# A change to a kernel

A Trainium2 kernel in raw Bass. Each change is traced through the code before it is run; then its result is given, and at the end why.

## The inputs

From the reference program:

~~~python
D_MODEL = 1024
BATCH = 1
SEQ = 128
DEPTH = 2
DEC_BATCH = 1
DEC_SEQ = 512
PAST_LEN = 256
GRID_W = 64
HEAD_DIM = 64
MIX_W = D_MODEL
H_A = 6
A_W = H_A * HEAD_DIM
H_B = 6
KV_B = 2
B_W = H_B * HEAD_DIM
H_C = 4
DIFF_HD = 32
C_W = H_C * 2 * DIFF_HD
CONV_W = 3
CHUNK = 64
Q_BLOCK = 128
ROPE_THETA = 10000.0
D_FF = 2816
N_EXP = 8
TOP_K = 2
D_FF_E = 1408
N_DENSE = (DEPTH + 1) // 2
N_MOE = DEPTH // 2
EPS = 1e-6
SPLIT_SIZES = (3 * A_W, A_W, 2 * H_A, 2 * H_A, B_W, KV_B * HEAD_DIM, KV_B * HEAD_DIM, C_W, C_W, C_W)
IN_COLS = 3 * A_W + A_W + 4 * H_A + B_W + 2 * KV_B * HEAD_DIM + 3 * C_W
kernel_name = 'hymba_deltanet_gqa_diff_dit_step'
~~~

The reference program's inputs, by name, type and shape:

~~~text
x_prompt: float32 [1, 128, 1024]
x_sample: float32 [1, 512, 1024]
state_delta: float32 [1, 2, 2, 6, 64, 64]
cache_gqa_k: float32 [1, 2, 256, 2, 64]
cache_gqa_v: float32 [1, 2, 256, 2, 64]
cache_diff_k: float32 [1, 2, 256, 4, 2, 32]
cache_diff_v: float32 [1, 2, 256, 4, 64]
c: float32 [1, 1024]
c_ctx: float32 [1024]
ada_w: float32 [2, 1024, 6144]
ada_b: float32 [2, 6144]
norm_mix: float32 [2, 1024]
norm_ffn: float32 [2, 1024]
w_in: float32 [2, 1024, 2968]
conv_w: float32 [2, 3, 1152]
dn_a_log: float32 [2, 2, 6]
dn_dt_bias: float32 [2, 2, 6]
dn_norm: float32 [2, 64]
gqa_q_norm: float32 [2, 64]
gqa_k_norm: float32 [2, 64]
diff_lambda: float32 [2, 4, 32]
diff_norm: float32 [2, 64]
w_out: float32 [2, 1024, 1024]
ffn_w_gu: float32 [1, 1024, 5632]
ffn_w_down: float32 [1, 2816, 1024]
moe_router: float32 [1, 1024, 8]
moe_w_gu: float32 [1, 8, 1024, 2816]
moe_w_down: float32 [1, 8, 1408, 1024]
final_norm: float32 [1024]
~~~

## The kernel

This version passes the check below. Parts that the changes do not touch are left out, as marked.

~~~python
import math
from contextlib import ExitStack, contextmanager
import numpy as np
import concourse.bass as bass
from concourse import mybir
# ... lines 6 to 11 stand in the diff
P = 128
D = 1024
KC = D // P
T = 640
NT = T // P
DEPTH = 2
HD = 64
HA = 6
# ... lines 20 to 22 left out
TM = IN_COLS - FM
Z0, BE0, AR0, QB0, KB0, VB0, QC0, KCC0, VC0 = 0, 384, 396, 408, 792, 920, 1048, 1304, 1560
TMT = TM // 4
PAST = 256
HB, KVB = 6, 2
HC, DHC = 4, 32
# ... lines 29 to 34 stand in the diff
C_ID, C_ONE, C_U, C_SL, C_LV = 0, 1, 2, 4, 6
NCONST = C_LV + 2 * NLEV
KEYS = P + PAST + 4 * P
# ... lines 38 to 47 stand in the diff
    sems = {n: nc.alloc_semaphore(f"{n}_{at}") for n in names.split()}
    with nc.Block() as block:
        yield block, sems
    nc.clear_and_free_semaphores(list(sems.values()))
    nc.all_engine_barrier()
def bcast_mid(ap, n):
    return ap.unsqueeze(1).to_broadcast([ap.shape[0], n, ap.shape[1]])
def bcast_last(ap, n):
    return ap.unsqueeze(2).to_broadcast([ap.shape[0], ap.shape[1], n])
class Kernel:
    def __init__(self, nc, i, o, ctx):
        self.nc, self.i, self.o = nc, i, o
        def sb(name, shape, dt=F32):
            return ctx.enter_context(nc.sbuf_tensor(name, shape, dt))
        self.ps = ctx.enter_context(nc.psum_tensor("ps", [P, 8, 512], F32))
        self.xT = sb("xT", [P, KC, T])
        self.hT = sb("hT", [P, KC, T])
        self.cst = sb("cst", [P, NCONST, P])
        self.cols = sb("cols", [P, 112 + 94])
# ... lines 67 to 72 stand in the diff
        return self.cst[:, n, :]
    def prologue(self):
        nc, i, ps = self.nc, self.i, self.ps
        NW = 24
        SL = 4
        with ExitStack() as scope:
            def sb(name, shape, dt=F32):
                return scope.enter_context(nc.sbuf_tensor(name, shape, dt))
            xin = sb("xin", [P, NT, D])
            rows = sb("rows", [P, 2, P])
            wr = sb("ada_ring", [P, SL, KC, 512])
            names = "consts_in x_in rows_in row_turned cols_out cond x_turned x_out mod_mm mod_out chain " + \
                " ".join(f"w_in{s}" for s in range(SL))
            with stage(nc, names) as (block, s):
                @block.sync
                def _(sp):
                    sp.dma_start(self.cst[:], i["consts"]).then_inc(s["consts_in"], 16)
                    for r0, n, src, half in (
                            (0, 96, i["ada_b"].rearrange("l (c p) -> (l c) p", p=P), 0),
                            (96, 8, i["c_ctx"].rearrange("(c p) -> c p", p=P), 0),
# ... lines 93 to 97 left out
                        sp.dma_start(rows[r0:r0 + n, half, :], src).then_inc(s["rows_in"], 16)
                    sp.dma_start(xin[:, 0, :], i["x_prompt"][0]).then_inc(s["x_in"], 16)
                    sp.dma_start(xin[:, 1:NT, :], i["x_sample"][0].rearrange("(t p) d -> p t d", p=P)
                                 ).then_inc(s["x_in"], 16)
                    for n in range(NW):
                        if n >= SL:
                            sp.wait_ge(s["mod_mm"], n - SL + 1)
                        l, j = divmod(n, 12)
                        sp.dma_start(wr[:, n % SL], i["ada_w"][l].rearrange("(c p) n -> p c n", p=P)
                                     [:, :, j * 512:(j + 1) * 512]).then_inc(s[f"w_in{n % SL}"], 16)
                @block.tensor
                def _(pe):
                    pe.wait_ge(s["consts_in"], 16)
                    pe.wait_ge(s["rows_in"], 7 * 16)
                    for half, n in ((0, 112), (1, 94)):
                        pe.transpose(ps[:, half, 0:n], rows[0:n, half, :], self.ident[0:n, 0:n]
                                     ).then_inc(s["row_turned"], 1)
                    pe.wait_ge(s["x_in"], 32)
                    for t in range(NT):
                        for g in range(2):
                            n = 2 * t + g
                            if n >= 4:
                                pe.wait_ge(s["x_out"], n - 3)
# ... lines 121 to 123 left out
                            mm.then_inc(s["x_turned"], 1)
                    pe.wait_ge(s["cond"], 1)
                    for n in range(NW):
                        pe.wait_ge(s[f"w_in{n % SL}"], 16 * (n // SL + 1))
# ... lines 128 to 132 left out
                        mm.then_inc(s["mod_mm"], 1)
                @block.scalar
                def _(act):
                    act.wait_ge(s["cols_out"], 2)
                    act.activation(self.condT[:].rearrange("p k s -> p s k"),
                                   self.cols[:, 96:112].rearrange("p (s k) -> p s k", s=2),
                                   ACT.Silu).then_inc(s["cond"], 1)
# ... lines 140 to 143 left out
                    dve.tensor_copy(self.cols[:, 0:112], ps[:, 0, 0:112]).then_inc(s["cols_out"], 1)
                    dve.tensor_copy(self.cols[:, 112:206], ps[:, 1, 0:94]).then_inc(s["cols_out"], 1)
# ... lines 146 to 164 left out
    def norm(self, mul, add):
        nc, ps, xT, hT = self.nc, self.ps, self.xT, self.hT
# ... lines 167 to 171 left out
                def _(act):
                    for k in range(0, KC, 2):
                        act.activation(sq[:, k], xT[:, k], ACT.Square).then_inc(s["squared"], 1)
                    act.wait_ge(s["ms"], 2)
                    act.activation(rstd[:], rstd[:], ACT.Sqrt).then_inc(s["root"], 1)
                    for k in range(KC):
                        act.wait_ge(s["scaled"], KC + k + 1)
                        for j, (a, b) in enumerate(STREAMS):
                            act.activation(hT[:, k, a:b], sq[:, k, a:b], ACT.Identity, scale=mul(k, j),
                                           bias=add(k, j) if add else 0.0).then_inc(s["moved"], 1)
# ... lines 182 to 184 left out
                        dve.tensor_tensor(sq[:, k], xT[:, k], xT[:, k], ALU.mult).then_inc(s["scaled"], 1)
# ... lines 186 to 195 left out
                        dve.tensor_tensor(sq[:, k], xT[:, k], rstd[:], ALU.mult).then_inc(s["scaled"], 1)
                @block.tensor
                def _(pe):
                    for k in range(KC):
                        if k % 2:
                            pe.wait_ge(s["scaled"], k // 2 + 1)
                        else:
                            pe.wait_ge(s["squared"], k // 2 + 1)
                        for j, (a, b) in enumerate(STREAMS):
                            mm = pe.matmul(ps[:, j, 0:b - a], self.ones, sq[:, k, a:b],
                                           start=(k == 0), stop=(k == KC - 1))
                    mm.then_inc(s["summed"], 1)
    def mixer(self, l):
        nc, i, ps = self.nc, self.i, self.ps
        with ExitStack() as scope:
            def sb(name, shape, dt=F32):
                return scope.enter_context(nc.sbuf_tensor(f"{name}_{l}", shape, dt))
# ... lines 213 to 228 left out
    def in_proj(self, l):
        nc, i, ps, tm = self.nc, self.i, self.ps, self.tm
        w = i["w_in"][l].rearrange("(c p) n -> p c n", p=P)
        SL = 3
# ... lines 233 to 235 left out
        with ExitStack() as scope:
            def sb(name, shape, dt=F32):
                return scope.enter_context(nc.sbuf_tensor(f"{name}_{l}", shape, dt))
# ... lines 239 to 247 left out
                def _(sp):
                    for n, (kind, c0, width) in enumerate(tiles):
                        m = n - SL
                        if m >= 0:
                            if m < 3:
                                sp.wait_ge(s["fm_mm"], 3 * (m + 1))
                            else:
                                sp.wait_ge(s["tm_mm"], NT * (m - 2))
                        sp.dma_start(view(n), w[:, :, c0:c0 + width]).then_inc(s[f"w_in{n % SL}"], 16)
                @block.gpsimd
                def _(pool):
                    pool.memset(pad[:, :, 0:1], 0.0).then_inc(s["padded"], 1)
                    pool.memset(pad[:, :, 129:131], 0.0).then_inc(s["padded"], 1)
                    pool.memset(pad[:, :, PADW - 1:PADW], 0.0).then_inc(s["padded"], 1)
# ... lines 262 to 341 left out
    def delta_prep(self, l):
        nc, i, ps, tm, qkv, bg = self.nc, self.i, self.ps, self.tm, self.qkv, self.bg
        with ExitStack() as scope:
            def sb(name, shape, dt=F32):
                return scope.enter_context(nc.sbuf_tensor(f"{name}_{l}", shape, dt))
# ... lines 347 to 354 left out
                def _(sp):
                    for j, name in enumerate(("dn_a_log", "dn_dt_bias")):
                        sp.dma_start(ab[:, j], i[name][l].partition_broadcast(P)).then_inc(s["par_in"], 16)
# ... lines 358 to 434 left out
    def delta_scan(self, l):
        nc, i, ps, qkv, bg = self.nc, self.i, self.ps, self.qkv, self.bg
        kqT, eg = self.kqT, self.eg
        W = HA * P
        with ExitStack() as scope:
            def sb(name, shape, dt=F32):
                return scope.enter_context(nc.sbuf_tensor(f"{name}_{l}", shape, dt))
            XT = sb("XT", [P, NT, 2, HA, P])
            AT = sb("AT", [P, NT, 2, HA, P])
            with ExitStack() as inner:
                def sbi(name, shape, dt=F32):
                    return inner.enter_context(nc.sbuf_tensor(f"{name}_{l}", shape, dt))
# ... lines 447 to 567 left out
            S = sb("S", [P, 2, 2, 3, HD])
# ... lines 569 to 579 left out
            with stage(nc, names) as (block, s):
# ... lines 581 to 593 left out
                def _(pool):
                    pool.memset(S[:, 0], 0.0).then_inc(s["s_zero"], 1)
                    for n, (st, t, d) in enumerate(steps):
                        pool.tensor_tensor(kd[d][:, t], qkv[:, t, HA:2 * HA, :], bcast_last(eg[:, 1, d, t, :], HD),
                                           ALU.mult).then_inc(s["kd"], 1)
# ... lines 599 to 642 left out
                def _(dve):
# ... lines 644 to 651 left out
                    for n0 in range(0, len(steps), 2):
# ... lines 653 to 671 left out
                        for n in (n0, n0 + 1):
# ... lines 673 to 675 left out
                            if n < 2:
                                first = d == 0
                            else:
                                first = n0 < 6
# ... lines 680 to 692 left out
    def attn_prep_and_attend(self, l):
        nc, i, ps, tm, mixed = self.nc, self.i, self.ps, self.tm, self.mixed
        lam_init = 0.8 - 0.6 * math.exp(-0.3 * l)
        with ExitStack() as scope:
            def sb(name, shape, dt=F32):
                return scope.enter_context(nc.sbuf_tensor(f"{name}_{l}", shape, dt))
# ... lines 699 to 706 left out
            with ExitStack() as inner:
                def sbi(name, shape, dt=F32):
                    return inner.enter_context(nc.sbuf_tensor(f"{name}_{l}", shape, dt))
# ... lines 710 to 724 left out
                with stage(nc, names) as (block, s):
# ... lines 726 to 821 left out
                    def _(pe):
# ... lines 823 to 829 left out
                        for t in range(NT):
# ... lines 831 to 842 left out
                            mm.then_inc(s["turned"], 1)
            NP = 4
            pr = sb("probs", [P, NP, 768])
# ... lines 846 to 860 left out
            def values(t, kt, kind, h):
                c0 = (h // 3) * HD if kind == "B" else h * HD
                base = VB0 if kind == "B" else VC0
                if t == 0:
                    return tm[:, 0, base + c0:base + c0 + HD]
# ... lines 866 to 872 stand in the diff
                        kind, t, h, mp = maps[m]
                        if m >= 2:
                            pe.wait_ge(s["probs"], m - 1)
                        k0, k1 = keys(t)
                        if kind == "B":
# ... lines 878 to 886 left out
                        mm.then_inc(s["scores"], 1)
                    def finish(u):
                        kind, t, h, ms = units[u]
                        n = nkeys(t) // P
                        pe.wait_ge(s["a_done"], u + 1)
                        if u >= 1:
                            pe.wait_ge(s["p_out"], u)
# ... lines 894 to 896 left out
                        mm.then_inc(s["pturn"], 1)
                    def weigh(u):
                        kind, t, h, ms = units[u]
                        n = nkeys(t) // P
                        pe.wait_ge(s["p_out"], u + 1)
# ... lines 902 to 917 left out
                def _(dve):
                    chain = Chain(dve, s["chain"])
                    def smax(m):
                        kind, t, h, mp = maps[m]
                        n = nkeys(t)
                        scale = HD ** -0.5 if kind == "B" else DHC ** -0.5
                        dve.wait_ge(s["scores"], m + 1)
                        sc = ps[:, 2 * (m % 2):2 * (m % 2) + 2, :].rearrange("p b n -> p (b n)")[:, 0:n]
                        dve.tensor_reduce(st[:, m % 8, 0:1], sc, AX.X, ALU.max).then_inc(s["smax"], 1)
                        dve.wait_ge(s["smax"], m + 1)
                        dve.tensor_scalar(st[:, m % 8, 1:2], st[:, m % 8, 0:1], -scale, None, ALU.mult).then_inc(s["nmax"], 1)
                    def combine(u):
# ... lines 930 to 948 left out
                            dve.tensor_copy(oC[:, t, h], ps[:, 6 + u % 2, 0:HD]).then_inc(s["o_out"], 1)
# ... lines 950 to 960 left out
                def _(act):
                    def probs(m, u):
                        kind, t, h, mp = maps[m]
                        n = nkeys(t)
                        scale = HD ** -0.5 if kind == "B" else DHC ** -0.5
# ... lines 966 to 1001 left out
                def _(act):
                    act.wait_ge(s["ms"], 1)
                    act.activation(dr[:], dr[:], ACT.Sqrt).then_inc(s["root"], 1)
                    for n in range(0, 2 * NT, 2):
                        self.mix_out(act.copy, act, s, n)
# ... lines 1007 to 1017 left out
    def mix_out(self, copy, eng, s, n):
        t, g = divmod(n, 2)
        eng.wait_ge(s["turned"], n + 1)
        copy(self.hT[:, 4 * g:4 * g + 4, t * P:(t + 1) * P],
             self.ps[:, n % 8, :].rearrange("p (c q) -> p c q", c=4)).then_inc(s["dve_out" if g else "act_out"], 1)
    def out_proj(self, l):
        nc, i, ps = self.nc, self.i, self.ps
        with ExitStack() as scope:
            w = scope.enter_context(nc.sbuf_tensor(f"w_out_{l}", [P, KC, D], F32))
            with stage(nc, "w0 w1 w2 w3 mm added") as (block, s):
                @block.sync
                def _(sp):
                    for q in range(4):
                        sp.dma_start(w[:, :, q * 256:(q + 1) * 256], i["w_out"][l].rearrange("(c p) n -> p c n", p=P)
                                     [:, :, q * 256:(q + 1) * 256]).then_inc(s[f"w{q}"], 16)
                @block.tensor
                def _(pe):
                    for m in range(KC):
                        pe.wait_ge(s[f"w{m // 2}"], 16)
                        if m >= 4:
                            pe.wait_ge(s["added"], 2 * (m - 3))
                        for k in range(KC):
                            for j, (a, b) in enumerate(STREAMS):
                                mm = pe.matmul(ps[:, 2 * (m % 4) + j, 0:b - a], w[:, k, m * P:(m + 1) * P], self.hT[:, k, a:b],
                                               start=(k == 0), stop=(k == KC - 1))
                        mm.then_inc(s["mm"], 1)
                @block.vector
                def _(dve):
                    for m in range(KC):
                        dve.wait_ge(s["mm"], m + 1)
                        for j, (a, b) in enumerate(STREAMS):
# ... lines 1049 to 1070 stand in the diff
                    sp.dma_start(io[:], i["iota"].partition_broadcast(P)).then_inc(s["io"], 16)
                @block.tensor
                def _(pe):
                    pe.wait_ge(s["w_in"], 16)
                    for t in range(NT):
                        for k in range(KC):
# ... lines 1077 to 1090 stand in the diff
                    dve.wait_ge(s["mm"], 1)
# ... lines 1092 to 1112 stand in the diff
        with ExitStack() as scope:
            def sb(name, shape, dt=F32):
                return scope.enter_context(nc.sbuf_tensor(f"{name}_{l}", shape, dt))
            wg = sb("w_gu_ring", [P, FC, 2, KC, P])
            wd = sb("w_dn_ring", [P, 4, FC, P])
            act_t = sb("act", [P, FC, T])
            names = "gu silu prod dn added chain gb gbo " + " ".join(f"g{j}" for j in range(FC)) + \
                " " + " ".join(f"d{j}" for j in range(4))
            gb = sb("gate_bc", [P, T]) if gT is not None else None
            sel = sb("sel", [NE, NE, P]) if gT is not None else None
            if gT is not None:
                names += " sel"
            with stage(nc, names) as (block, s):
                @block.sync
                def _(sp):
                    if gT is not None:
                        sp.dma_start(sel[:], i["sel"]).then_inc(s["sel"], 16)
                    def load(e, j):
                        for half in range(2):
                            sp.dma_start(wg[:, j, half], w_gu(e, half, j)).then_inc(s[f"g{j}"], 16)
# ... lines 1133 to 1138 left out
                    with sp.Fori(1, n_exp) as e:
                        for j in range(FC):
                            sp.wait_ge(s["gu"], e * FC - FC + j + 1)
# ... lines 1142 to 1208 left out
                def _(dve):
                    def body(e):
# ... lines 1211 to 1215 left out
                        for j in range(FC):
                            for q, (a, b) in enumerate(STREAMS):
                                dve.wait_ge(s["silu"], (e * FC + j) * 2 + q + 1)
                                y = act_t[:, j, a:b]
                                ins = dve.tensor_tensor(y, y, ps[:, 4 * (j % 2) + 2 + q, 0:b - a], ALU.mult)
                                if gT is not None:
                                    ins.then_inc(s["chain"], 1)
                                    dve.wait_ge(s["chain"], (e * FC + j) * 2 + q + 1)
                                    ins = dve.tensor_tensor(y, y, gb[:, a:b], ALU.mult)
# ... lines 1225 to 1235 left out
    def store(self):
        nc, ps = self.nc, self.ps
        with ExitStack() as scope:
            y = scope.enter_context(nc.sbuf_tensor("y_out", [P, NT, D], F32))
            with stage(nc, "turned out_act out_dve stored") as (block, s):
                @block.tensor
                def _(pe):
                    for n in range(2 * NT):
                        t, g = divmod(n, 2)
                        if n >= 8:
                            pe.wait_ge(s["out_dve" if g else "out_act"], t - 3)
                        for c in range(4):
                            mm = pe.transpose(ps[:, n % 8, c * P:(c + 1) * P], self.hT[:, 4 * g + c, t * P:(t + 1) * P], self.ident)
                        mm.then_inc(s["turned"], 1)
                @block.scalar
                def _(act):
                    for t in range(NT):
                        act.wait_ge(s["turned"], 2 * t + 1)
                        act.copy(y[:, t, 0:512], ps[:, (2 * t) % 8, :]).then_inc(s["out_act"], 1)
                @block.vector
                def _(dve):
                    for t in range(NT):
                        dve.wait_ge(s["turned"], 2 * t + 2)
                        dve.tensor_copy(y[:, t, 512:D], ps[:, (2 * t + 1) % 8, :]).then_inc(s["out_dve"], 1)
                @block.sync
                def _(sp):
                    for t in range(NT):
                        sp.wait_ge(s["out_act"], t + 1)
                        sp.wait_ge(s["out_dve"], t + 1)
                        dst = self.o["yp"][0] if t == 0 else self.o["ys"][0, (t - 1) * P:t * P, :]
                        sp.dma_start(dst, y[:, t]).then_inc(s["stored"], 16)
                    sp.wait_ge(s["stored"], 16 * NT)
def build_program(nc, i, o, stop=None):
    with ExitStack() as ctx:
        k = Kernel(nc, i, o, ctx)
        k.prologue()
        for l in range(DEPTH):
            k.norm(lambda c, j: k.amul[:, l, 0, c, j:j + 1], lambda c, j: k.mod[:, l, 0, c, j:j + 1])
            k.mixer(l)
            k.norm(lambda c, j: k.amul[:, l, 1, c, j:j + 1], lambda c, j: k.mod[:, l, 3, c, j:j + 1])
            if l == 0:
                w1 = i["ffn_w_gu"][0].rearrange("(c p) (h e j n) -> p h e j c n", p=P, h=2, e=2, n=P)
# ... lines 1278 to 1288 stand in the diff
    a = np.arange(P)
    r, c = a[:, None], a[None, :]
    t = [r == c, np.ones((P, P)), r <= c, r >= c, r > c, r < c]
    for d in range(2):
        j, i_ = r, c
        for lev in range(NLEV):
# ... lines 1295 to 1299 left out
    pos = np.arange(4 * P)
    row, col = (pos // 64).astype(np.float32), (pos % 64).astype(np.float32)
    parts = []
    for hd in (HD, DHC):
        nf = hd // 4
        inv = np.float32(10000.0) ** (-np.arange(nf, dtype=np.float32) / np.float32(nf))
        ang = np.stack([row[:, None] * inv, col[:, None] * inv], axis=1)
        cs, sn = np.cos(ang), np.sin(ang)
        parts.append(np.stack([cs, cs], axis=2).reshape(4 * P, hd))
        parts.append(np.stack([-sn, sn], axis=2).reshape(4 * P, hd))
    rope = np.concatenate(parts, axis=1).astype(np.float32).reshape(4, P, 192).transpose(1, 0, 2)
    sel = np.zeros((NE, NE, P), np.float32)
# ... lines 1312 to 1318 stand in the diff
        "moe_w_gu", "moe_w_down", "final_norm"]
_OUTS = {"yp": (1, P, D), "ys": (1, 4 * P, D), "state": (1, DEPTH, 2, HA, HD, HD), "gk": (1, DEPTH, P, KVB, HD),
         "gv": (1, DEPTH, P, KVB, HD), "dk": (1, DEPTH, P, HC, 2, DHC), "dv": (1, DEPTH, P, HC, HD)}
def kernel(**inputs):
    import concourse.bacc as bacc
    from concourse.bass_utils import run_bass_kernel_spmd
    nc = bacc.Bacc("TRN2", target_bir_lowering=False, num_devices=1)
    arrays, ins, outs = {}, {}, {}
    given = {n: np.ascontiguousarray(inputs[n]) for n in _INS}
    given.update(shape_constants())
    for name, a in given.items():
        arrays[f"in_{name}"] = a
        ins[name] = nc.dram_tensor(f"in_{name}", a.shape, mybir.dt.from_np(a.dtype), kind="ExternalInput").ap()
    for name, shape in _OUTS.items():
        outs[name] = nc.dram_tensor(f"out_{name}", shape, F32, kind="ExternalOutput").ap()
# ... lines 1334 to 1336 left out
~~~

## The check

Each version is built for the chip and then run in the instruction-level simulator with its race detector on. The run must end, and the outputs must be finite and agree with the reference within bounds. A version can fail by a data race, a semaphore race, a deadlock, NaN or inf, wrong values, a read of memory that it has not written, or a refusal by the build. The simulator fills memory that was never written with NaN and refuses most reads of bytes that still belong to an earlier tile.

## Change 1, to the kernel above

~~~diff
--- before.py
+++ after.py
@@ -6,6 +6,7 @@
 F32 = mybir.dt.float32
 I32 = mybir.dt.int32
 U32 = mybir.dt.uint32
+F32R = mybir.dt.float32r
 ACT = mybir.ActivationFunctionType
 ALU = mybir.AluOpType
 AX = mybir.AxisListType
@@ -29,6 +30,8 @@
 DFF = 1408
 FC = DFF // P
 NE = 8
+BLK = 256
+RMAX = 2 * T // BLK + NE - 1
 EPS = 1e-6
 STREAMS = ((0, P), (P, T))
 NLEV = 7
@@ -38,10 +41,11 @@
 class Chain:
     def __init__(self, eng, sem):
         self.eng, self.sem, self.n = eng, sem, 0
-    def __call__(self, ins):
+    def __call__(self, ins, wait=True):
         self.n += 1
         ins.then_inc(self.sem, 1)
-        self.eng.wait_ge(self.sem, self.n)
+        if wait:
+            self.eng.wait_ge(self.sem, self.n)
 @contextmanager
 def stage(nc, names):
     at = nc.next_id()
@@ -67,6 +71,8 @@
         self.condT = sb("condT", [P, KC, 2])
         self.mod = sb("mod", [P, DEPTH, 6, KC, 2])
         self.amul = sb("amul", [P, DEPTH, 2, KC, 2])
+        self.slots_h = nc.dram_tensor("slots_h", [(RMAX + 1) * BLK, D], F32).ap()
+        self.slots_y = nc.dram_tensor("slots_y", [RMAX * BLK, D], F32).ap()
         self.ident = self.cst[:, C_ID, :]
         self.ones = self.cst[:, C_ONE, :]
     def c(self, n):
@@ -866,7 +872,22 @@
                 if kt < 2:
                     return (vB if kind == "B" else vC)[:, kt, c0:c0 + HD]
                 return tm[:, kt - 1, base + c0:base + c0 + HD]
-            with stage(nc, "scores smax nmax probs rsum a_done pturn p_out pv o_out chain sc1") as (block, s):
+            zero = sb("zeros", [P, 2 * D])
+            with stage(nc, "scores smax nmax probs a_done pturn p_out pv o_out chain zeroed filled") as (block, s):
+                if l == 0:
+                    @block.gpsimd
+                    def _(pool):
+                        pool.memset(zero[:], 0.0).then_inc(s["zeroed"], 1)
+                    @block.sync
+                    def _(sp):
+                        sp.wait_ge(s["zeroed"], 1)
+                        n = 0
+                        for slots in (self.slots_h, self.slots_y):
+                            for r in range(slots.shape[0] // BLK):
+                                sp.dma_start(slots[r * BLK:(r + 1) * BLK].rearrange("(p a) d -> p (a d)", a=2), zero[:]
+                                             ).then_inc(s["filled"], 16)
+                                n += 1
+                        sp.wait_ge(s["filled"], 16 * n)
                 @block.tensor
                 def _(pe):
                     def scores(m):
@@ -1049,22 +1070,39 @@
                             x = self.xT[:, m, a:b]
                             dve.scalar_tensor_tensor(out=x, in0=ps[:, 2 * (m % 4) + j, 0:b - a], scalar=self.mod[:, l, 2, m, j:j + 1],
                                                      in1=x, op0=ALU.mult, op1=ALU.add).then_inc(s["added"], 1)
-    def router(self, gT):
+    def moe(self, l):
+        nc, i, ps = self.nc, self.i, self.ps
+        slots_h, slots_y = self.slots_h, self.slots_y
+        with ExitStack() as outer:
+            def sbo(name, shape, dt=F32):
+                return outer.enter_context(nc.sbuf_tensor(name, shape, dt))
+            pos = sbo("slot_of_choice", [P, 2, NT], U32)
+            w = sbo("choice_weight", [P, NT, 2])
+            meta = sbo("round_table", [P, RMAX + 2], I32)
+            self.route(pos, w, meta)
+            self.rounds(meta)
+            self.combine(l, pos, w)
+    def route(self, pos, w, meta):
         nc, i, ps = self.nc, self.i, self.ps
         with ExitStack() as scope:
             def sb(name, shape, dt=F32):
                 return scope.enter_context(nc.sbuf_tensor(name, shape, dt))
             rw = sb("router_w", [P, KC, NE])
+            htok = sb("h_tokens", [P, NT, D])
             lg = sb("logits", [P, NT, NE])
             top = sb("top", [P, NT, 8])
             idx = sb("top_idx", [P, NT, 8], U32)
             idf = sb("top_idx_f", [P, NT, 2])
-            w = sb("top_w", [P, NT, 2])
             e = sb("top_e", [P, NT, 1])
-            io = sb("iota8", [P, NE])
-            ga = sb("gate_a", [P, NT, NE])
-            gb = sb("gate_b", [P, NT, NE])
-            with stage(nc, "w_in mm chain diff expd gate turned io") as (block, s):
+            io = sb("iota", [P, 16])
+            oh = sb("chosen", [P, 2, NT, NE])
+            both = sb("chosen_both", [P, NT, NE])
+            blocks = sb("blocks", [P, NE])
+            ends = sb("block_ends", [P, 2, NE])
+            tmp = sb("route_tmp", [P, 16, NE])
+            posf = sb("slot_f", [P, 2, NT])
+            metaf = sb("round_table_f", [P, RMAX + 2])
+            with stage(nc, "w_in io mm chain diff expd both count turned h_act h_dve slots scattered") as (block, s):
                 @block.sync
                 def _(sp):
                     sp.dma_start(rw[:], i["moe_router"][0].rearrange("(c p) e -> p c e", p=P)).then_inc(s["w_in"], 16)
@@ -1077,14 +1115,26 @@
                             mm = pe.matmul(ps[:, 0, t * NE:(t + 1) * NE], self.hT[:, k, t * P:(t + 1) * P], rw[:, k, :],
                                            start=(k == 0), stop=(k == KC - 1))
                     mm.then_inc(s["mm"], 1)
-                    pe.wait_ge(s["gate"], 1)
-                    for t in range(NT):
-                        mm = pe.transpose(ps[0:NE, 1 + t // 4, (t % 4) * P:(t % 4 + 1) * P], ga[:, t, :], self.ident)
-                    mm.then_inc(s["turned"], 1)
+                    for n in range(2 * NT):
+                        t, g = divmod(n, 2)
+                        if n >= 6:
+                            pe.wait_ge(s["h_dve" if g else "h_act"], t - 2)
+                        for c in range(4):
+                            mm = pe.transpose(ps[:, 2 + n % 6, c * P:(c + 1) * P], self.hT[:, 4 * g + c, t * P:(t + 1) * P], self.ident)
+                        mm.then_inc(s["turned"], 1)
+                    pe.wait_ge(s["both"], 1)
+                    for t in range(NT + 1):
+                        for u in range(min(t + 1, NT)):
+                            mm = pe.matmul(ps[:, 1, t * NE:(t + 1) * NE], self.c(C_SL + 1) if u == t else self.ones, both[:, u, :],
+                                           start=(u == 0), stop=(u == min(t, NT - 1)))
+                    mm.then_inc(s["count"], 1)
                 @block.scalar
                 def _(act):
                     act.wait_ge(s["diff"], 1)
                     act.activation(e[:], e[:], ACT.Exp).then_inc(s["expd"], 1)
+                    for t in range(NT):
+                        act.wait_ge(s["turned"], 2 * t + 1)
+                        act.copy(htok[:, t, 0:512], ps[:, 2 + (2 * t) % 6, :]).then_inc(s["h_act"], 1)
                 @block.vector
                 def _(dve):
                     chain = Chain(dve, s["chain"])
@@ -1092,21 +1142,289 @@
                     dve.wait_ge(s["io"], 16)
                     chain(dve.tensor_copy(lg[:].rearrange("p t e -> p (t e)"), ps[:, 0, 0:NT * NE]))
                     for t in range(NT):
-                        chain(dve.max(top[:, t], lg[:, t]))
-                        chain(dve.max_index(idx[:, t], top[:, t], lg[:, t]))
+                        chain(dve.max(top[:, t], lg[:, t]), wait=t == NT - 1)
+                    for t in range(NT):
+                        chain(dve.max_index(idx[:, t], top[:, t], lg[:, t]), wait=t == NT - 1)
+                    dve.tensor_tensor(e[:], top[:, :, 1:2], top[:, :, 0:1], ALU.subtract).then_inc(s["diff"], 1)
+                    dve.wait_ge(s["diff"], 1)
                     chain(dve.tensor_copy(idf[:], idx[:, :, 0:2]))
-                    dve.tensor_tensor(e[:], top[:, :, 1:2], top[:, :, 0:1], ALU.subtract).then_inc(s["diff"], 1)
+                    for t in range(NT):
+                        for q in range(2):
+                            chain(dve.tensor_scalar(oh[:, q, t], io[:, 0:NE], idf[:, t, q:q + 1], None, ALU.is_equal),
+                                  wait=t == NT - 1 and q)
+                    dve.tensor_tensor(both[:], oh[:, 0], oh[:, 1], ALU.add).then_inc(s["both"], 1)
                     dve.wait_ge(s["expd"], 1)
                     chain(dve.tensor_scalar(w[:, :, 1:2], e[:], 1.0, None, ALU.add))
                     chain(dve.reciprocal(w[:, :, 0:1], w[:, :, 1:2]))
                     chain(dve.tensor_tensor(w[:, :, 1:2], w[:, :, 0:1], e[:], ALU.mult))
                     for t in range(NT):
-                        chain(dve.tensor_scalar(ga[:, t], io[:], idf[:, t, 0:1], w[:, t, 0:1], ALU.is_equal, ALU.mult))
-                        chain(dve.tensor_scalar(gb[:, t], io[:], idf[:, t, 1:2], w[:, t, 1:2], ALU.is_equal, ALU.mult))
-                    dve.tensor_tensor(ga[:], ga[:], gb[:], ALU.add).then_inc(s["gate"], 1)
-                    dve.wait_ge(s["turned"], 1)
-                    chain(dve.tensor_copy(gT[0:NE, 0:512], ps[0:NE, 1, :]))
-                    chain(dve.tensor_copy(gT[0:NE, 512:T], ps[0:NE, 2, 0:P]))
+                        dve.wait_ge(s["turned"], 2 * t + 2)
+                        dve.tensor_copy(htok[:, t, 512:D], ps[:, 2 + (2 * t + 1) % 6, :]).then_inc(s["h_dve"], 1)
+                    dve.wait_ge(s["count"], 1)
+                    cnt = ps[:, 1, NT * NE:(NT + 1) * NE]
+                    chain(dve.tensor_scalar(blocks[:], cnt, 0.0, None, ALU.is_gt))
+                    for q in range(1, -(-T // BLK)):
+                        chain(dve.tensor_scalar(ends[:, 0], cnt, float(q * BLK), None, ALU.is_gt))
+                        chain(dve.tensor_tensor(blocks[:], blocks[:], ends[:, 0], ALU.add))
+                    chain(dve.tensor_copy(ends[:, 0], blocks[:]))
+                    for n, step in enumerate((1, 2, 4)):
+                        a, b = n % 2, 1 - n % 2
+                        chain(dve.tensor_copy(ends[:, b, 0:step], ends[:, a, 0:step]))
+                        chain(dve.tensor_tensor(ends[:, b, step:], ends[:, a, step:], ends[:, a, 0:NE - step], ALU.add))
+                    chain(dve.tensor_tensor(tmp[:, 0:16], bcast_mid(ends[:, 1], 16), bcast_last(io[:], NE), ALU.is_le))
+                    chain(dve.tensor_reduce(metaf[:, 0:RMAX + 1], tmp[:, 0:RMAX + 1], AX.X, ALU.add))
+                    chain(dve.tensor_scalar(metaf[:, 0:RMAX + 1], metaf[:, 0:RMAX + 1], float(NE - 1), None, ALU.min))
+                    chain(dve.tensor_copy(metaf[:, RMAX + 1:RMAX + 2], ends[:, 1, NE - 1:NE]))
+                    chain(dve.tensor_copy(meta[:], metaf[:]))
+                    chain(dve.tensor_tensor(blocks[:], ends[:, 1], blocks[:], ALU.subtract))
+                    chain(dve.tensor_scalar(blocks[:], blocks[:], float(BLK), None, ALU.mult))
+                    chain(dve.tensor_tensor(tmp[:, 0:NT], ps[:, 1, 0:NT * NE].rearrange("p (t e) -> p t e", e=NE),
+                                            bcast_mid(blocks[:], NT), ALU.add))
+                    for q in range(2):
+                        chain(dve.tensor_tensor(oh[:, q], oh[:, q], tmp[:, 0:NT], ALU.mult))
+                        chain(dve.tensor_reduce(posf[:, q], oh[:, q], AX.X, ALU.add))
+                    dve.tensor_copy(pos[:], posf[:]).then_inc(s["slots"], 1)
+                @block.gpsimd
+                def _(pool):
+                    pool.wait_ge(s["slots"], 1)
+                    for t in range(NT):
+                        pool.wait_ge(s["h_act"], t + 1)
+                        pool.wait_ge(s["h_dve"], t + 1)
+                        for q in range(2):
+                            pool.indirect_dma_start(self.slots_h, bass.IndirectOffsetOnAxis(pos[:, q, t:t + 1], 0),
+                                                    htok[:, t, :], None).then_inc(s["scattered"], 16)
+                    pool.wait_ge(s["scattered"], 16 * 2 * NT)
+    def rounds(self, meta):
+        nc, i, ps = self.nc, self.i, self.ps
+        SL = 3
+        GU, W3 = 2 * KC * P, 2 * KC * P + D
+        last = [9, 10, 8]
+        loads = [4, 4, 3]
+        wgu = i["moe_w_gu"][0].rearrange("e (c p) (h j n) -> e p h j c n", p=P, h=2, n=P)
+        wdn = i["moe_w_down"][0].rearrange("e (j p) n -> e j p n", p=P)
+        yv = self.slots_y.rearrange("(r a p) d -> r p a d", a=2, p=P)
+        hv = self.slots_h.rearrange("(r a p) d -> r p a d", a=2, p=P)
+        with ExitStack() as scope:
+            def sb(name, shape, dt=F32):
+                return scope.enter_context(nc.sbuf_tensor(name, shape, dt))
+            raw = sb("w_raw", [P, SL, W3])
+            whi = sb("w_hi", [P, SL, W3], F32R)
+            wlo = sb("w_lo", [P, SL, W3], F32R)
+            hblk = sb("h_block", [P, 2, D])
+            hhi = sb("h_hi", [P, KC, BLK], F32R)
+            hlo = sb("h_lo", [P, KC, BLK], F32R)
+            sg = sb("silu_g", [P, 2, BLK])
+            ahi = sb("act_hi", [P, 2, BLK], F32R)
+            alo = sb("act_lo", [P, 2, BLK], F32R)
+            y = sb("y_block", [P, 2, D])
+            TB = (2, 3, 0, 1)
+            names = ("blk_in turned h_hi h_lo w_hi w_lo gu silu prod a_hi a_lo dn y_act y_dve y_store y_free "
+                     + " ".join(f"raw{q}" for q in range(SL)))
+            def gu(t, j, half, k):
+                o = (half * KC + k) * P
+                return t[:, j % SL, o:o + P]
+            def dn(t, j, half):
+                return t[:, j % SL, GU + 512 * half:GU + 512 * half + 512]
+            def quarter(n):
+                return n // 2, 4 * (n % 2)
+            with stage(nc, names) as (block, s):
+                @block.sync
+                def _(sp):
+                    def load_w(e, j):
+                        q = j % SL
+                        for half in range(2):
+                            o = half * KC * P
+                            sp.dma_start(raw[:, q, o:o + KC * P].rearrange("p (c n) -> p c n", c=KC),
+                                         wgu[e, :, half, j]).then_inc(s[f"raw{q}"], 16)
+                        sp.dma_start(raw[:, q, GU:W3], wdn[e, j]).then_inc(s[f"raw{q}"], 16)
+                    rounds = sp.value_load(meta[0:1, RMAX + 1:RMAX + 2], min_val=1, max_val=RMAX)
+                    e0 = sp.value_load(meta[0:1, 0:1], min_val=0, max_val=NE - 1)
+                    sp.dma_start(hblk[:], hv[0]).then_inc(s["blk_in"], 16)
+                    for j in range(SL):
+                        load_w(e0, j)
+                    with sp.Fori(0, rounds) as r:
+                        sp.wait_ge(s["turned"], 4 * r + 4)
+                        sp.dma_start(hblk[:], hv[r + 1]).then_inc(s["blk_in"], 16)
+                        e = sp.value_load(meta[0:1, bass.ds(r, 1)], min_val=0, max_val=NE - 1)
+                        for j in range(SL, FC):
+                            sp.wait_ge(s["w_hi"], 11 * r + (j - SL) + 1)
+                            sp.wait_ge(s["w_lo"], 11 * r + (j - SL) + 1)
+                            load_w(e, j)
+                        en = sp.value_load(meta[0:1, bass.ds(r + 1, 1)], min_val=0, max_val=NE - 1)
+                        for j in range(SL):
+                            sp.wait_ge(s["w_hi"], 11 * r + last[j] + 1)
+                            sp.wait_ge(s["w_lo"], 11 * r + last[j] + 1)
+                            load_w(en, j)
+                    sp.wait_ge(s["blk_in"], 16 * rounds + 16)
+                    for q in range(SL):
+                        sp.wait_ge(s[f"raw{q}"], 48 * (loads[q] * rounds + 1))
+                    sp.nop()
+                @block.tensor
+                def _(pe):
+                    rounds = pe.value_load(meta[0:1, RMAX + 1:RMAX + 2], min_val=1, max_val=RMAX)
+                    pe.nop().then_inc(s["dn"], 11)
+                    def turn(r):
+                        pe.wait_ge(s["blk_in"], 16 * r + 16)
+                        for n in range(4):
+                            a, c0 = quarter(n)
+                            for c in range(4):
+                                mm = pe.transpose(ps[:, TB[n], c * P:(c + 1) * P], hblk[:, a, (c0 + c) * P:(c0 + c + 1) * P], self.ident)
+                            mm.then_inc(s["turned"], 1)
+                    def down(r, j):
+                        pe.wait_ge(s["a_lo"], 11 * r + j + 1)
+                        if j == 0:
+                            pe.wait_ge(s["y_act"], 2 * r + 2)
+                            pe.wait_ge(s["y_dve"], 2 * r + 2)
+                        for a in range(2):
+                            for n, (x, wt) in enumerate(((ahi, whi), (ahi, wlo), (alo, whi))):
+                                for half in range(2):
+                                    mm = pe.matmul(ps[:, 4 + 2 * a + half, :], x[:, j % 2, a * P:(a + 1) * P], dn(wt, j, half),
+                                                   start=(j == 0 and n == 0), stop=(j == FC - 1 and n == 2))
+                        mm.then_inc(s["dn"], 1)
+                    turn(0)
+                    with pe.Fori(0, rounds) as r:
+                        pe.wait_ge(s["h_lo"], 4 * r + 4)
+                        for j in range(FC):
+                            pe.wait_ge(s["w_lo"], 11 * r + j + 1)
+                            pe.wait_ge(s["prod"], 11 * r + (11, 10)[j] if j < 2 else 11 * r + 11 + j - 1)
+                            for half in range(2):
+                                for k in range(KC):
+                                    for n, (wt, x) in enumerate(((whi, hhi), (whi, hlo), (wlo, hhi))):
+                                        mm = pe.matmul(ps[:, j % 2, half * BLK:(half + 1) * BLK], gu(wt, j, half, k), x[:, k, :],
+                                                       start=(k == 0 and n == 0), stop=(k == KC - 1 and n == 2))
+                            mm.then_inc(s["gu"], 1)
+                            if j:
+                                down(r, j - 1)
+                        pe.wait_ge(s["prod"], 11 * r + 22)
+                        turn(r + 1)
+                        down(r, FC - 1)
+                @block.scalar
+                def _(act):
+                    rounds = act.value_load(meta[0:1, RMAX + 1:RMAX + 2], min_val=1, max_val=RMAX)
+                    act.nop().then_inc(s["y_act"], 2)
+                    def take_block(r):
+                        for n in range(4):
+                            a, c0 = quarter(n)
+                            act.wait_ge(s["turned"], 4 * r + n + 1)
+                            act.copy(hhi[:, c0:c0 + 4, a * P:(a + 1) * P], ps[:, TB[n], :].rearrange("p (c q) -> p c q", c=4)
+                                     ).then_inc(s["h_hi"], 1)
+                    def split(r, j):
+                        q = j % SL
+                        act.wait_ge(s[f"raw{q}"], 48 * (loads[q] * r + j // SL + 1))
+                        act.wait_ge(s["dn"], 11 * r + last[q] + 1 if j < SL else 11 * r + 11 + j - SL + 1)
+                        act.copy(whi[:, q, :], raw[:, q, :]).then_inc(s["w_hi"], 1)
+                    take_block(0)
+                    with act.Fori(0, rounds) as r:
+                        split(r, 0)
+                        split(r, 1)
+                        for j in range(FC):
+                            act.wait_ge(s["gu"], 11 * r + j + 1)
+                            if j == 0:
+                                act.wait_ge(s["prod"], 11 * r + 11)
+                            else:
+                                act.wait_ge(s["prod"], 11 * r + 11 + max(j - 1, 0))
+                            act.activation(sg[:, j % 2, :], ps[:, j % 2, 0:BLK], ACT.Silu).then_inc(s["silu"], 1)
+                            act.wait_ge(s["prod"], 11 * r + 11 + j + 1)
+                            act.wait_ge(s["dn"], 11 * r + 11 + max(j - 1, 0))
+                            act.copy(ahi[:, j % 2, :], sg[:, j % 2, :]).then_inc(s["a_hi"], 1)
+                            if j + 2 < FC:
+                                split(r, j + 2)
+                        take_block(r + 1)
+                        act.wait_ge(s["dn"], 11 * r + 22)
+                        act.wait_ge(s["y_free"], r + 1)
+                        for half in range(2):
+                            act.copy(y[:, 0, 512 * half:512 * half + 512], ps[:, 4 + half, :]).then_inc(s["y_act"], 1)
+                @block.vector
+                def _(dve):
+                    rounds = dve.value_load(meta[0:1, RMAX + 1:RMAX + 2], min_val=1, max_val=RMAX)
+                    dve.nop().then_inc(s["prod"], 11)
+                    dve.nop().then_inc(s["y_dve"], 2)
+                    def take_block(r):
+                        for n in range(4):
+                            a, c0 = quarter(n)
+                            dve.wait_ge(s["h_hi"], 4 * r + n + 1)
+                            dve.tensor_tensor(hlo[:, c0:c0 + 4, a * P:(a + 1) * P], ps[:, TB[n], :].rearrange("p (c q) -> p c q", c=4),
+                                              hhi[:, c0:c0 + 4, a * P:(a + 1) * P].bitcast(F32), ALU.subtract).then_inc(s["h_lo"], 1)
+                    def split(r, j):
+                        q = j % SL
+                        dve.wait_ge(s["w_hi"], 11 * r + j + 1)
+                        dve.tensor_tensor(wlo[:, q, :], raw[:, q, :], whi[:, q, :].bitcast(F32), ALU.subtract).then_inc(s["w_lo"], 1)
+                    take_block(0)
+                    with dve.Fori(0, rounds) as r:
+                        split(r, 0)
+                        split(r, 1)
+                        for j in range(FC):
+                            dve.wait_ge(s["silu"], 11 * r + j + 1)
+                            g = sg[:, j % 2, :]
+                            dve.tensor_tensor(g, g, ps[:, j % 2, BLK:2 * BLK], ALU.mult).then_inc(s["prod"], 1)
+                            if j + 2 < FC:
+                                split(r, j + 2)
+                            dve.wait_ge(s["a_hi"], 11 * r + j + 1)
+                            dve.tensor_tensor(alo[:, j % 2, :], g, ahi[:, j % 2, :].bitcast(F32), ALU.subtract).then_inc(s["a_lo"], 1)
+                        take_block(r + 1)
+                        dve.wait_ge(s["dn"], 11 * r + 22)
+                        dve.wait_ge(s["y_free"], r + 1)
+                        for half in range(2):
+                            dve.tensor_copy(y[:, 1, 512 * half:512 * half + 512], ps[:, 6 + half, :]).then_inc(s["y_dve"], 1)
+                @block.gpsimd
+                def _(pool):
+                    rounds = pool.value_load(meta[0:1, RMAX + 1:RMAX + 2], min_val=1, max_val=RMAX)
+                    pool.nop().then_inc(s["y_free"], 1)
+                    with pool.Fori(0, rounds) as r:
+                        pool.wait_ge(s["y_act"], 2 * r + 4)
+                        pool.wait_ge(s["y_dve"], 2 * r + 4)
+                        pool.dma_start(yv[r], y[:]).then_inc(s["y_store"], 16)
+                        pool.wait_ge(s["y_store"], 16 * r + 16)
+                        pool.nop().then_inc(s["y_free"], 1)
+    def combine(self, l, pos, w):
+        nc, i, ps = self.nc, self.i, self.ps
+        with ExitStack() as scope:
+            y1 = scope.enter_context(nc.sbuf_tensor("y_first", [P, NT, D], F32))
+            y2 = scope.enter_context(nc.sbuf_tensor("y_second", [P, NT, D], F32))
+            with stage(nc, "first scaled summed turned added " + " ".join(f"g{t}" for t in range(NT))) as (block, s):
+                @block.gpsimd
+                def _(pool):
+                    for t in range(NT):
+                        for q, y in ((0, y1), (1, y2)):
+                            pool.indirect_dma_start(y[:, t, :], None, self.slots_y, bass.IndirectOffsetOnAxis(pos[:, q, t:t + 1], 0)
+                                                    ).then_inc(s[f"g{t}"], 16)
+                    for t in range(NT):
+                        pool.wait_ge(s[f"g{t}"], 32)
+                @block.scalar
+                def _(act):
+                    for t in range(NT):
+                        act.wait_ge(s[f"g{t}"], 32)
+                        act.activation(y1[:, t, :], y1[:, t, :], ACT.Copy, scale=w[:, t, 0:1]).then_inc(s["scaled"], 1)
+                @block.vector
+                def _(dve):
+                    def add(n):
+                        t, g = divmod(n, 2)
+                        dve.wait_ge(s["turned"], n + 1)
+                        for c in range(4):
+                            x = self.xT[:, 4 * g + c, t * P:(t + 1) * P]
+                            ins = dve.scalar_tensor_tensor(out=x, in0=ps[:, n % 8, c * P:(c + 1) * P],
+                                                           scalar=self.mod[:, l, 5, 4 * g + c, min(t, 1):min(t, 1) + 1],
+                                                           in1=x, op0=ALU.mult, op1=ALU.add)
+                        ins.then_inc(s["added"], 1)
+                    for t in range(NT):
+                        dve.wait_ge(s["scaled"], t + 1)
+                        dve.scalar_tensor_tensor(out=y1[:, t, :], in0=y2[:, t, :], scalar=w[:, t, 1:2], in1=y1[:, t, :],
+                                                 op0=ALU.mult, op1=ALU.add).then_inc(s["summed"], 1)
+                        if t:
+                            add(2 * t - 2)
+                            add(2 * t - 1)
+                    add(2 * NT - 2)
+                    add(2 * NT - 1)
+                @block.tensor
+                def _(pe):
+                    for n in range(2 * NT):
+                        t, g = divmod(n, 2)
+                        pe.wait_ge(s["summed"], t + 1)
+                        if n >= 8:
+                            pe.wait_ge(s["added"], n - 7)
+                        for c in range(4):
+                            mm = pe.transpose(ps[:, n % 8, c * P:(c + 1) * P], y1[:, t, (4 * g + c) * P:(4 * g + c + 1) * P], self.ident)
+                        mm.then_inc(s["turned"], 1)
     def ffn(self, l, n_exp, w_gu, w_dn, gT=None):
         nc, i, ps = self.nc, self.i, self.ps
         SG = 4
@@ -1278,11 +1596,7 @@
                 w2 = i["ffn_w_down"][0].rearrange("(e j p) (m n) -> e m p j n", e=2, p=P, n=P)
                 k.ffn(l, 2, lambda e, half, j: w1[:, half, e, j], lambda e, m: w2[e, m])
             else:
-                w1 = i["moe_w_gu"][0].rearrange("e (c p) (h j n) -> e p h j c n", p=P, h=2, n=P)
-                w2 = i["moe_w_down"][0].rearrange("e (j p) (m n) -> e m p j n", p=P, n=P)
-                with nc.sbuf_tensor("gate_rows", [NE, T], F32) as gT:
-                    k.router(gT)
-                    k.ffn(l, NE, lambda e, half, j: w1[e, :, half, j], lambda e, m: w2[e, m], gT)
+                k.moe(l)
         k.norm(lambda c, j: k.cols[:, 112 + 32 + c:][:, 0:1], None)
         k.store()
 def shape_constants():
@@ -1312,7 +1626,7 @@
     for e in range(NE):
         sel[e, e] = 1.0
     return {"consts": np.ascontiguousarray(consts), "rope": np.ascontiguousarray(rope),
-            "iota": np.arange(NE, dtype=np.float32), "sel": sel}
+            "iota": np.arange(16, dtype=np.float32), "sel": sel}
 _INS = ["x_prompt", "x_sample", "state_delta", "cache_gqa_k", "cache_gqa_v", "cache_diff_k", "cache_diff_v", "c",
         "c_ctx", "ada_w", "ada_b", "norm_mix", "norm_ffn", "w_in", "conv_w", "dn_a_log", "dn_dt_bias", "dn_norm",
         "gqa_q_norm", "gqa_k_norm", "diff_lambda", "diff_norm", "w_out", "ffn_w_gu", "ffn_w_down", "moe_router",
~~~

### Trace

1. Hunks in order.
- `F32R`, `BLK = 256`, `RMAX = 2*640//256 + 8 - 1 = 12`.
- `Chain.__call__` gains `wait`.
- DRAM scratch `slots_h` (13·256 rows) and `slots_y` (12·256 rows).
- Attention stage: `rsum` and `sc1` leave the name list, `zeroed` and `filled` join; `zero` [128, 2048]; layer 0 zero-fills both scratch tensors.
- `router` becomes `moe`/`route`: banks 0 (logits), 1 (counts), 2–7 (transposes); indirect scatter into `slots_h`.
- `rounds`: dynamic loops on five engines; F32R hi/lo splits; banks 0–1 (gate/up), `TB = (2, 3, 0, 1)` (transposes), 4–7 (down); counters pre-credited by `nop().then_inc`.
- `combine`: indirect gather, scale, transpose, add into `xT`.
- `build_program` calls `k.moe(l)`; `iota` grows to 16.

2. Removed names. Do `s["rsum"]` or `s["sc1"]` still get looked up? The printed attention lines never use them; the rest of that stage is left out.

3. Zero fill. `memset` → `zeroed` → SP issues 13 + 12 = 25 DMAs to disjoint row blocks, then `wait_ge(filled, 400)`, the full count. Every scratch row is written in layer 0, several stage barriers before `hv[r + 1]` is read. The largest index is r+1 = 12, inside 13 blocks. Whether 8 KiB more fits in the attention scope cannot be summed from the printed lines.

4. `route`, PSUM banks. Transpose n goes to bank 2 + n%6. n=6 (t=3, g=0) takes bank 2 and waits `h_act >= 1`, the copy of n=0. n=9 (t=4, g=1) takes bank 5 and waits `h_dve >= 2`, the copy of n=3. Count matmuls in bank 1 run group after group in disjoint columns, each opened with `start`. VectorE reads bank 1 only after `count`. Cycle test: ScalarE's copies follow `diff`, VectorE's follow `expd`, and both depend only on `mm` and `io`. No cycle forms.

5. `route`, chain. With `wait=False` the last call waits for the cumulative n, so `top`, `idx` and `oh` are complete before they are read. `wait=t == NT - 1 and q` is true at t=4, q=1. The rewrite `oh[:, q] *= tmp` follows `count`, which follows `both`. `C_SL + 1 = 5` selects `r < c`, which counts strictly earlier tokens. The prefix steps write b = 1, 0, 1, so the result lies in `ends[:, 1]`, as read. `tmp[:, r, e] = ends[e] <= r` summed over e gives the expert of round r, clamped to 7. Scatter indices are unique, and `scattered` is awaited at 160.

6. `rounds`, space per partition. `raw`, `whi`, `wlo`: 3·3072·4 = 36 KiB each, 108 KiB. `hblk`, `hhi`, `hlo`, `y` take 32 KiB; `sg`, `ahi`, `alo` take 6 KiB. `xT`, `hT`, `cst` take 50 KiB, small tensors about 2 KiB. The total is near 198 KiB against about 208, so it fits.

7. Weight ring. Slot 0 serves j = 0,3,6,9, slot 1 serves 1,4,7,10, slot 2 serves 2,5,8, matching `loads = [4,4,3]` and `last = [9,10,8]`. Each load adds 48. ScalarE waits 48·(loads·r + j//3 + 1). The next load on a slot is issued only after `w_hi` and `w_lo` of the previous occupant, so one load per semaphore is in flight. `blk_in`: `hv[r+1]` is issued after `turned >= 4r+4`, which follows the wait for 16r+16.

8. `dn` values. After the pre-credit of 11, `down(r, j)` brings `dn` to 11r+12+j. `split(r, j)` for j≥3 waits 11r+9+j, which is `down(r, j-3)`, the last reader of that slot. For j<3 it waits 11r+last+1. At r=1, slot 0, that is 21 = `down(0, 9)`. At r=0 the values are 10, 11 and 9.

9. Do those r=0 waits name values the semaphore takes? `pe.nop().then_inc(s["dn"], 11)` moves `dn` from 0 to 11 in one update. ScalarE's first `split(0, 0)` executes `wait_ge(dn, 10)`, and `split(0, 2)` executes `wait_ge(dn, 9)`. Both thresholds fall strictly inside that one update, and no producer's count ends at 9 or 10. TensorE does the same on `prod`: `11*r + (11, 10)[j]` gives 10 at r=0, j=1, inside `dve.nop().then_inc(s["prod"], 11)`. That wait is preceded by the one for 11 at j=0. The `dn >= 10` wait has no such predecessor on ScalarE. The Trainium skill does not say how the detector treats such a threshold. It is a wait that does not correspond to one increment, and it runs on every schedule in round 0.

10. Increments on `nop`. The Trainium skill, "PSUM — Partial Sum Buffer", states that an increment on a nop is not a completion signal and can fire ahead of earlier engine instructions. Here the pre-credits come before any engine work in their streams. The in-loop `pool.nop().then_inc(y_free)` follows `wait_ge(y_store, 16r+16)`, also a sequencer action. So no data is published early. `dn`, `prod`, `y_act` and `y_dve` are each raised both by a sequencer nop and by engine instructions.

11. Bank reuse in `rounds`. For j≥2, `gu(j)` writes bank j%2 after `prod >= 11r+10+j`, the product of j−2, which itself follows the Silu of j−2. Both halves share a bank, but the half-0 group closes before half 1 starts. ScalarE's read precedes VectorE's through `silu`. `turn(r+1)` waits `prod >= 11r+22`, the last product, before it overwrites banks 0 and 1. The next `gu`, in round r+1, waits `h_lo >= 4r+8`. `down(r, 0)` waits `y_act` and `y_dve` at 2r+2, the evacuation of round r−1.

12. SBUF reuse. The Silu into `sg[j%2]` must follow `alo(j-2)`, which reads it. For j≥2 the wait is on `prod(j-2)`, which precedes that read. ScalarE had earlier waited for `prod(j-1)`, issued behind `alo(j-2)` in VectorE's FIFO queue, which gives a transitive order. `ahi` waits `dn(j-2)`. `wlo` and `alo` inherit those waits through `w_hi` and `a_hi`. `hhi` is rewritten after `turned`, which follows all `gu` matmuls of the round. These close, the `sg` one by queue order only.

13. Operand legality. F32R outputs from `act.copy` and `tensor_tensor`, and a semaphore update of 11 on a nop, are new. The Trainium skill gives no rule against the first. Its key constraints say compute semaphores increment by 1, which these pre-credits do not. A build refusal stays possible.

14. `combine`. Each `g{t}` is awaited at the full 32. Bank n%8 at n=8 waits `added >= 1`. VectorE issues `add(0)` after `summed` for t=1, so there is no cycle. Each instruction has at most one PSUM input.

15. Weighing. The data orderings and the indices close. The open item met on every schedule is the set of round-0 waits inside the 11-step pre-credits, first `wait_ge(dn, 10)` in `split(0, 0)`. A build refusal over F32R, the nop updates or a left-out name would come earlier but is only possible. The `sg` reuse as a data race would come later. The forecast is a semaphore race, with a pass the next most likely result.

Verdict before the run: it fails with a semaphore race (chance of passing: 36 in 100).

### Result

The version passed the check.

## Why change 1 passed

A near version failed with a data race:

~~~text
RaceCondition: Single-core race (core 0)
READ(top) without proper synchronization with prior op WRITE(top) which is DVE instruction #1531, but this READ is only synchronized with DVE instructions through #1530.
Prior Instruction I-15243 : DVE Max wait:S[chain_15109]>=1 out=[dt.float32@top_set:[[40, 128], [1, 8]]] in=[dt.float32@logits_set:[[40, 128], [1, 8]]] 
Current Instruction I-15250 : DVE MaxIndex wait:S[chain_15109]>=2 out=[dt.uint32@top_idx_set:[[40, 128], [1, 8]]] in=[dt.float32@top_set:[[40, 128], [1, 8]], dt.float32@logits_set:[[40, 128], [1, 8]]] 
~~~

From that version to this one (the hunks that bear on the fault; 4 others are left out):

~~~diff
--- before.py
+++ after.py
@@ -42,8 +42,9 @@
     def __init__(self, eng, sem):
         self.eng, self.sem, self.n = eng, sem, 0
-    def __call__(self, ins):
+    def __call__(self, ins, wait=True):
         self.n += 1
         ins.then_inc(self.sem, 1)
-        self.eng.wait_ge(self.sem, self.n)
+        if wait:
+            self.eng.wait_ge(self.sem, self.n)
 @contextmanager
 def stage(nc, names):
@@ -1136,8 +1143,7 @@
                     chain(dve.tensor_copy(lg[:].rearrange("p t e -> p (t e)"), ps[:, 0, 0:NT * NE]))
                     for t in range(NT):
-                        dve.max(top[:, t], lg[:, t])
-                    chain(dve.nop())
-                    for t in range(NT):
-                        dve.max_index(idx[:, t], top[:, t], lg[:, t])
+                        chain(dve.max(top[:, t], lg[:, t]), wait=t == NT - 1)
+                    for t in range(NT):
+                        chain(dve.max_index(idx[:, t], top[:, t], lg[:, t]), wait=t == NT - 1)
                     dve.tensor_tensor(e[:], top[:, :, 1:2], top[:, :, 0:1], ALU.subtract).then_inc(s["diff"], 1)
                     dve.wait_ge(s["diff"], 1)
@@ -1145,6 +1151,6 @@
                     for t in range(NT):
                         for q in range(2):
-                            dve.tensor_scalar(oh[:, q, t], io[:, 0:NE], idf[:, t, q:q + 1], None, ALU.is_equal)
-                    chain(dve.nop())
+                            chain(dve.tensor_scalar(oh[:, q, t], io[:, 0:NE], idf[:, t, q:q + 1], None, ALU.is_equal),
+                                  wait=t == NT - 1 and q)
                     dve.tensor_tensor(both[:], oh[:, 0], oh[:, 1], ALU.add).then_inc(s["both"], 1)
                     dve.wait_ge(s["expd"], 1)
~~~

The tightest place is VectorE reading its own output in `route`. In `chain(dve.max(top[:, t], lg[:, t]), wait=t == NT - 1)` every `max` carries its own increment. After the `lg` copy (1) they count 2 to 6, and the one wait is `chain >= 6`, before any `max_index` reads `top`.

The near version left the five `max` bare and followed them with `chain(dve.nop())`. In its message MaxIndex I-15250 waits `chain >= 2`, the nop's increment, and is synchronized only through #1530, likely the `lg` copy, while Max I-15243 is #1531. The rule is in the Trainium skill, "PSUM — Partial Sum Buffer": an increment on a nop can fire before earlier engine instructions complete. The `is_equal` writes of `oh` had the same nop (its race not run). They now count 13 to 22 with a wait at 22.

The message is stricter than the Trainium skill, "VectorE: DVE Perf Modes", which measured that one intervening VectorE instruction removes the stale read; the named pair has four `max` between them. The last `oh` write and `both` had none.

The nop increments left in `rounds` publish no unfinished engine work: they precede it, or follow `wait_ge(y_store, ...)`. The pass settles nothing about the chip.

The trace in hindsight. Step 9 went wrong: "It is a wait that does not correspond to one increment". Step 15 then ranked it first. The thresholds 10, 11 and 9 are counted correctly, but it was assumed without checking that a threshold must equal a value the semaphore takes.

The printed code shows otherwise. Only TensorE raises `dn`, and `pe.nop().then_inc(s["dn"], 11)` is its first update, ahead of every `down`. One update therefore meets `dn >= 9`, 10 and 11 on every schedule. For these three waits of round 0 no earlier reader of `whi` exists to wait for. `prod >= 10` is met the same way by VectorE's pre-credit. So the leading suspicion names lines that stand in the passing version without fault.

Step 13's refusal did not occur: the build took updates of 11 and 2, though the skill's key constraints name 1 for compute semaphores (on the chip, not run). Step 12 is also wrong to say that the `sg` reuse closes "by queue order only": for j≥2 TensorE waits in `down(r, j-2)` for `a_lo` of j−2 before it issues `gu(j)`, and the Silu of j waits for that `gu`, so semaphores order it too. The other steps' numbers hold on recount, step 11's `prod >= 11r+10+j` for j≥2 (at j=0 and j=1 the code waits for 11r+11 and 11r+10). Step 5 closed the real risk.

To carry over. When a loop's semaphore is pre-credited by a nop, check which increments can first meet each round-0 wait: a threshold inside that nop's update, where it is the first update of the semaphore and only one engine raises it, is met by that update alone. A nop increment is to be distrusted when it is placed behind engine instructions whose output the waiter reads, with no wait or drain for them in between.
